# A change to a kernel

A Trainium2 kernel in Tile. Each change is traced through the code before it is run; then its result is given, and at the end why.

## The inputs

From the reference program:

~~~python
D_MODEL = 1024
BATCH = 1
SEQ = 2048
DEPTH = 1
CHUNK = 64
POOL_WIDTH = D_MODEL // 2
POOL_GROUPS = 4
POOL_GROUP_DIM = POOL_WIDTH // POOL_GROUPS
POOL_WINDOWS = (2, 4, 8, 16)
CONV_WIDTH = D_MODEL // 2
CONV_K = 31
D_FF = 4 * D_MODEL
IN_COLS = POOL_WIDTH + 2 * CONV_WIDTH + 2 * D_MODEL
EPS = 1e-6
kernel_name = "hybrid_pool_conformer_conv_gated_block"
_drawn_inputs = setup_inputs
def setup_inputs(seed: int = 0) -> dict:
    key = jax.random.key(seed)
    ks = jax.random.split(key, 20)
    L, D = DEPTH, D_MODEL
    nrm = lambda k, shape, fan_in: jax.random.normal(k, shape, jnp.float32) * (fan_in ** -0.5)
    gain = lambda k, shape: 1.0 + 0.05 * jax.random.normal(k, shape, jnp.float32)
    return {
        "x": jax.random.normal(ks[0], (BATCH, SEQ, D), jnp.float32),
        "norm_mix_pre": gain(ks[1], (L, D)),
        "w_in": nrm(ks[2], (L, D, IN_COLS), D),
        "pool_w": nrm(ks[3], (L, POOL_GROUPS, POOL_GROUP_DIM, POOL_GROUP_DIM), POOL_GROUP_DIM),
        "pool_scale": gain(ks[4], (L, POOL_WIDTH)),
        "w_pool_out": nrm(ks[5], (L, POOL_WIDTH, D), POOL_WIDTH),
        "conv_w": nrm(ks[6], (L, CONV_K, CONV_WIDTH), CONV_K),
        "conv_b": 0.02 * jax.random.normal(ks[7], (L, CONV_WIDTH), jnp.float32),
        "conv_ln_g": gain(ks[8], (L, CONV_WIDTH)),
        "conv_ln_b": 0.02 * jax.random.normal(ks[9], (L, CONV_WIDTH), jnp.float32),
        "w_conv_out": nrm(ks[10], (L, CONV_WIDTH, D), CONV_WIDTH),
        "w_o": nrm(ks[11], (L, D, D), D),
        "norm_mix_post": gain(ks[12], (L, D)),
        "norm_mlp_pre": gain(ks[13], (L, D)),
        "w_up": nrm(ks[14], (L, D, D_FF), D),
        "w_down": nrm(ks[15], (L, D_FF, D), D_FF),
        "norm_mlp_post": gain(ks[16], (L, D)),
    }
def setup_inputs(seed=0):
    import zlib
    import numpy as np
    out = dict(_drawn_inputs(seed))
    spreads = {}
    factors = {'conv_b': 3.583, 'conv_ln_b': 6.818}
    for name, (base, spread) in spreads.items():
        noise = np.random.default_rng([zlib.crc32(name.encode()), seed]).standard_normal(out[name].shape)
        drawn = base * np.exp(spread * noise) if base else spread * noise
        out[name] = __import__('jax').numpy.asarray(drawn.astype(out[name].dtype))
    for name, factor in factors.items():
        out[name] = (out[name] * factor).astype(out[name].dtype)
    return out
~~~

## The kernel

This version passes the check below.

~~~python
from contextlib import ExitStack
import concourse.bass as bass
import concourse.tile as tile
from concourse import mybir
from concourse._compat import with_exitstack
from concourse.masks import make_identity
F32 = mybir.dt.float32
F32R = mybir.dt.float32r
I32 = mybir.dt.int32
AF = mybir.ActivationFunctionType
ALU = mybir.AluOpType
NOSYNC = mybir.DependencyInfo(mybir.DependencyClass.NoSync, mybir.DependencyReason.SCHED_ONLY)
P = 128
D = 1024
SEQ = 2048
T = 512
NB = SEQ // T
DC = D // P
CW = 512
CC = CW // P
TAPS = 31
DFF = 4096
WINDOWS = (2, 4, 8, 16)
HALO = 16
EPS = 1e-6
AHEAD = 150
MAGIC = float(0x5F3759DF)
C_PRE = 0
C_PSC = 8
C_CB = 12
C_LG = 16
C_LB = 20
C_POST = 24
C_MPRE = 32
C_MPOST = 40
C_CNT = 48
C_CW = C_CNT + 4 * HALO
NCONST = C_CW + CC * TAPS
def f32(ap):
    return ap.bitcast(F32)
@with_exitstack
def block_kernel(
    ctx: ExitStack,
    tc: tile.TileContext,
    xt: bass.AP,
    w_in: bass.AP,
    w_pool: bass.AP,
    w_po: bass.AP,
    w_co: bass.AP,
    w_o: bass.AP,
    w_up: bass.AP,
    w_down: bass.AP,
    params: bass.AP,
    out: bass.AP,
):
    nc = tc.nc
    def pool(name, bufs, **kw):
        return ctx.enter_context(tc.tile_pool(name=name, bufs=bufs, **kw))
    PS = dict(space=bass.MemoryType.PSUM)
    p_const = pool("const", 1)
    p_a = pool("pa", 16)
    p_b = pool("pb", 16)
    p_x = pool("px", 16)
    p_acc = pool("pacc", 8)
    p_yz = pool("pyz", 9)
    p_tr = pool("ptr", 6)
    p_u = pool("pu", 2)
    p_s = pool("psc", 2)
    p_ss = pool("pss", 2)
    p_r = pool("prr", 2)
    p_dg = pool("pdg", 1)
    p_sm = pool("psm", 4)
    p_wr = pool("pwr", 2)
    p_wh = pool("pwh", 3)
    p_wl = pool("pwl", 3)
    ps_mm = pool("psmm", 5, **PS)
    ps_st = pool("psst", 1, **PS)
    ps_rb = pool("psrb", 2, **PS)
    seq = [0]
    def nm(s):
        seq[0] += 1
        return f"{s}_{seq[0]}"
    def mk(pl, tag, dt=F32, shape=(P, T)):
        return pl.tile(list(shape), dt, tag=tag, name=nm(tag))
    cst = p_const.tile([P, NCONST], F32, tag="cst", name="cst")
    nc.sync.dma_start(cst, params)
    ident = p_const.tile([P, P], F32, tag="ident", name="ident")
    make_identity(nc, ident)
    ones = p_const.tile([P, P], F32, tag="ones", name="ones")
    nc.gpsimd.memset(ones, 1.0)
    inv_d = p_const.tile([P, 1], F32, tag="invd", name="inv_d")
    nc.gpsimd.memset(inv_d, 1.0 / D)
    inv_c = p_const.tile([P, 1], F32, tag="invc", name="inv_c")
    nc.gpsimd.memset(inv_c, 1.0 / CW)
    mean_c = p_const.tile([P, P], F32, tag="meanc", name="mean_c")
    nc.gpsimd.memset(mean_c, 1.0 / CW)
    v = [p_const.tile([P, TAPS - 1 + T], F32, tag=f"v{c}", name=f"v{c}") for c in range(CC)]
    uh = [p_const.tile([P, HALO], F32, tag=f"uh{c}", name=f"uh{c}") for c in range(CC)]
    for c in range(CC):
        nc.gpsimd.memset(v[c][:, : TAPS - 1], 0.0)
        nc.gpsimd.memset(uh[c], 0.0)
    def col(i):
        return cst[:, i : i + 1]
    def load_w(src, n=D):
        with tc.high_priority(offset=AHEAD):
            raw = mk(p_wr, "wr", F32, (P, D))
            hi = mk(p_wh, "wh", F32R, (P, D))
            lo = mk(p_wl, "wl", F32R, (P, D))
            nc.sync.dma_start(raw[:, :n], src)
            nc.scalar.copy(hi[:, :n], raw[:, :n])
            nc.vector.tensor_tensor(lo[:, :n], raw[:, :n], f32(hi[:, :n]), op=ALU.subtract)
        return hi, lo
    def product(w, at, rhs, lab="mm", c0=0, c1=T):
        ps = ps_mm.tile([P, T], F32, tag="mm", name=nm(lab))
        n = len(rhs)
        order = [(0, k, p) for k in range(n - 1) for p in (0, 1)]
        order += [(1, k, 0) for k in range(n - 1)]
        order += [(0, n - 1, 0), (0, n - 1, 1), (1, n - 1, 0)]
        for i, (wp, k, xp) in enumerate(order):
            nc.tensor.matmul(
                ps[:, c0:c1],
                w[wp][:, (at + k) * P : (at + k + 1) * P],
                rhs[k][xp][:, c0:c1],
                start=(i == 0),
                stop=(i == len(order) - 1),
            )
        return ps[:, c0:c1]
    def split(src, pl, tag):
        hi = mk(pl, tag, F32R)
        lo = mk(pl, tag, F32R)
        nc.scalar.copy(hi, src)
        i = nc.vector.tensor_tensor(lo, src, f32(hi), op=ALU.subtract)
        return (hi, lo), i
    def add_square(ss, src, first):
        if first:
            nc.scalar.activation(ss, src, AF.Square)
        else:
            sq = mk(p_tr, "tr")
            nc.scalar.activation(sq, src, AF.Square)
            nc.vector.tensor_tensor(ss, ss, sq, op=ALU.add)
    def inv_rms(ss, inv_n):
        G = T // P
        st = mk(ps_st, "st", F32, (P, G))
        for g in range(G):
            nc.tensor.matmul(
                st[:, g : g + 1], ss[:, g * P : (g + 1) * P], inv_n, start=True, stop=True
            )
        a = mk(p_sm, "sa", F32, (P, G))
        nc.vector.tensor_scalar(a, st, EPS, None, op0=ALU.add)
        h = mk(p_sm, "sh", I32, (P, G))
        nc.vector.tensor_scalar(h, a.bitcast(I32), 1, None, op0=ALU.logical_shift_right)
        y = mk(p_sm, "sy", I32, (P, G))
        nc.vector.tensor_scalar(y, h, -1.0, MAGIC, op0=ALU.mult, op1=ALU.add)
        y = f32(y)
        for _ in range(3):
            t = mk(p_sm, "s1", F32, (P, G))
            nc.vector.tensor_tensor(t, y, y, op=ALU.mult)
            t2 = mk(p_sm, "s2", F32, (P, G))
            nc.vector.scalar_tensor_tensor(t2, t, -0.5, a, op0=ALU.mult, op1=ALU.mult)
            y2 = mk(p_sm, "sy", F32, (P, G))
            nc.vector.scalar_tensor_tensor(y2, t2, 1.5, y, op0=ALU.add, op1=ALU.mult)
            y = y2
        dg = mk(p_dg, "dg", F32)
        nc.vector.tensor_tensor(
            dg.rearrange("p (g q) -> p g q", g=G),
            ident.unsqueeze(1).to_broadcast([P, G, P]),
            y.unsqueeze(2).to_broadcast([P, G, P]),
            op=ALU.mult,
        )
        rb = mk(ps_rb, "rb")
        nc.tensor.matmul(rb, ones, dg, start=True, stop=True)
        return rb
    def load_x(b):
        x = []
        for c in range(DC):
            t = mk(p_x, "x")
            nc.sync.dma_start(t, xt[b, :, c * T : (c + 1) * T])
            x.append(t)
        return x
    def norm_in(x):
        ss = mk(p_ss, "ss")
        for c in range(DC):
            add_square(ss, x[c], c == 0)
        rb = inv_rms(ss, inv_d)
        r = mk(p_r, "r")
        nc.scalar.copy(r, rb)
        return r
    def normed(x, r, gain, pl, tag, after=None):
        h = []
        for c in range(DC):
            t = mk(p_tr, "tr")
            i = nc.vector.scalar_tensor_tensor(t, x[c], col(gain + c), r, op0=ALU.mult, op1=ALU.mult)
            if after is not None:
                tc.add_manual_dep(i.ins, after, NOSYNC, reason="slots")
            hc, _ = split(t, pl, tag)
            h.append(hc)
        return h
    def glu(h, first):
        for c in range(CC):
            if not first:
                nc.vector.tensor_copy(v[c][:, : TAPS - 1], v[c][:, T:])
            w = load_w(w_in[12 - CC + c])
            pg = product(w, 0, h, 'glug')
            sg = mk(p_tr, "tr")
            nc.scalar.activation(sg, pg, AF.Sigmoid)
            w = load_w(w_in[4 + c])
            pa = product(w, 0, h, 'glua')
            nc.vector.tensor_tensor(v[c][:, TAPS - 1 :], pa, sg, op=ALU.mult)
    def conv_steps(z):
        y = []
        for c in range(CC):
            acc = mk(p_yz, "yz")
            y.append(acc)
            for k in range(TAPS):
                wk = col(C_CW + c * TAPS + k)
                if k == 0:
                    nc.vector.tensor_scalar(
                        acc, v[c][:, :T], wk, col(C_CB + c), op0=ALU.mult, op1=ALU.add
                    )
                else:
                    nc.vector.scalar_tensor_tensor(
                        acc, v[c][:, k : k + T], wk, acc, op0=ALU.mult, op1=ALU.add
                    )
                yield
        sm = mk(p_ss, "ss")
        nc.vector.tensor_tensor(sm, y[0], y[1], op=ALU.add)
        for c in range(2, CC):
            nc.vector.tensor_tensor(sm, sm, y[c], op=ALU.add)
        mu = mk(ps_rb, "rb")
        nc.tensor.matmul(mu, mean_c, sm, start=True, stop=True)
        yield
        ss = mk(p_ss, "ss")
        for c in range(CC):
            nc.vector.tensor_tensor(y[c], y[c], mu, op=ALU.subtract)
            add_square(ss, y[c], c == 0)
            yield
        rb = inv_rms(ss, inv_c)
        yield
        for c in range(CC):
            nc.vector.tensor_tensor(y[c], y[c], rb, op=ALU.mult)
            sg = mk(p_tr, "tr")
            nc.scalar.activation(sg, y[c], AF.Sigmoid, scale=col(C_LG + c), bias=col(C_LB + c))
            ln = mk(p_tr, "tr")
            nc.scalar.activation(ln, y[c], AF.Identity, scale=col(C_LG + c), bias=col(C_LB + c))
            nc.vector.tensor_tensor(y[c], ln, sg, op=ALU.mult)
            zc, _ = split(y[c], p_yz, "yz")
            z.append(zc)
            yield
    def pooled(g, ps, first):
        w = WINDOWS[g]
        u = mk(p_u, "u", F32, (P, HALO + T))
        nc.vector.tensor_copy(u[:, :HALO], uh[g])
        nc.scalar.copy(u[:, HALO:], ps)
        nc.vector.tensor_copy(uh[g], u[:, T:])
        s, m = u, 1
        while m < w:
            lo = HALO - (w - 2 * m)
            s2 = mk(p_s, "s", F32, (P, HALO + T))
            nc.vector.tensor_tensor(
                s2[:, lo:], s[:, lo:], s[:, lo - m : HALO + T - m], op=ALU.add
            )
            s, m = s2, 2 * m
        if first:
            nc.vector.tensor_tensor(
                s[:, HALO : HALO + w],
                s[:, HALO : HALO + w],
                cst[:, C_CNT + g * HALO : C_CNT + g * HALO + w],
                op=ALU.mult,
            )
        t = mk(p_tr, "tr")
        nc.vector.scalar_tensor_tensor(
            t, s[:, HALO:], 1.0 / w, u[:, HALO:], op0=ALU.mult, op1=ALU.subtract
        )
        return t
    def mixer(b, h, z, pl, tag, bg):
        pw = load_w(w_pool, CW)
        pin = []
        for g in range(CC):
            ps = product(load_w(w_in[g]), 0, h, 'pool')
            t = pooled(g, ps, b == 0)
            pin.append(split(t, pl, tag)[0])
            bg(7)
        mixed = []
        ma = []
        def mix(g):
            ps = product(pw, g, [pin[g]], 'mix')
            hi, lo = mk(pl, tag, F32R), mk(pl, tag, F32R)
            nc.scalar.activation(hi, ps, AF.Copy, scale=col(C_PSC + g))
            nc.vector.scalar_tensor_tensor(
                lo, ps, col(C_PSC + g), f32(hi), op0=ALU.mult, op1=ALU.subtract
            )
            mixed.append((hi, lo))
        wpo = wco = None
        for m in range(DC):
            pg = product(load_w(w_in[12 + m]), 0, h, 'ga')
            if m == 0:
                for g in range(CC):
                    mix(g)
            sg = mk(p_tr, "tr")
            nc.scalar.activation(sg, pg, AF.Sigmoid)
            if m % 2 == 0:
                wpo = load_w(w_po[m // 2])
            pa = product(wpo, CC * (m % 2), mixed, 'A')
            t = mk(p_acc, "acc")
            nc.vector.tensor_tensor(t, pa, sg, op=ALU.mult)
            ma.append(t)
            bg(14)
        bg(1000)
        merged = []
        last = None
        for m in range(DC):
            pg = product(load_w(w_in[20 + m]), 0, h, 'gb')
            sg = mk(p_tr, "tr")
            nc.scalar.activation(sg, pg, AF.Sigmoid)
            if m % 2 == 0:
                wco = load_w(w_co[m // 2])
            pb = product(wco, CC * (m % 2), z, 'B')
            nc.vector.tensor_tensor(sg, pb, sg, op=ALU.mult)
            nc.vector.tensor_tensor(sg, sg, ma[m], op=ALU.add)
            hl, last = split(sg, pl, tag)
            merged.append(hl)
        return merged, last.ins.name
    def out_proj(merged):
        o = []
        ss = mk(p_ss, "ss")
        for m in range(DC):
            ps = product(load_w(w_o[m]), 0, merged, 'wo')
            t = mk(p_acc, "acc")
            nc.scalar.copy(t, ps)
            add_square(ss, ps, m == 0)
            o.append(t)
        return o, ss
    def residual(x, o, ss, gain):
        rb = inv_rms(ss, inv_d)
        for m in range(DC):
            nc.vector.scalar_tensor_tensor(o[m], o[m], col(gain + m), rb, op0=ALU.mult, op1=ALU.mult)
            nc.vector.tensor_tensor(x[m], x[m], o[m], op=ALU.add)
            yield m
    def mlp(h2, pl, tag, bg, at_end):
        acc = []
        ss = None
        name = None
        for q in range(4):
            f = []
            for j in range(8):
                ps = product(load_w(w_up[8 * q + j]), 0, h2, 'up')
                t = mk(p_tr, "tr")
                nc.scalar.activation(t, ps, AF.Relu)
                nc.scalar.activation(t, t, AF.Square)
                hl, last = split(t, pl, tag)
                name = last.ins.name
                f.append(hl)
                bg(3)
            if q == 3:
                at_end(name)
                ss = mk(p_ss, "ss")
            for m in range(DC):
                ps = product(load_w(w_down[8 * q + m]), 0, f, 'down')
                if q == 0:
                    t = mk(p_acc, "acc")
                    acc.append(t)
                    nc.scalar.copy(t, ps)
                else:
                    nc.vector.tensor_tensor(acc[m], acc[m], ps, op=ALU.add)
                if q == 3:
                    add_square(ss, acc[m], m == 0)
                bg(3)
        return acc, ss
    A, B = (p_a, "a"), (p_b, "b")
    x = load_x(0)
    r = norm_in(x)
    h = normed(x, r, C_PRE, *A)
    glu(h, True)
    z = []
    conv = conv_steps(z)
    def bg(n):
        for _ in range(n):
            if next(conv, 0) == 0:
                break
    for b in range(NB):
        z_now = z
        merged, name = mixer(b, h, z_now, *B, bg)
        if b + 1 < NB:
            xn = load_x(b + 1)
            rn = norm_in(xn)
            hg = normed(xn, rn, C_PRE, *A, after=name)
        o, ss = out_proj(merged)
        ss2 = mk(p_ss, "ss")
        for m in residual(x, o, ss, C_POST):
            add_square(ss2, x[m], m == 0)
        h2 = normed(x, inv_rms(ss2, inv_d), C_MPRE, *B)
        if b + 1 < NB:
            glu(hg, False)
            z = []
            conv = conv_steps(z)
        nxt = []
        def at_end(name):
            if b + 1 < NB:
                nxt.extend(normed(xn, rn, C_PRE, *B, after=name))
        acc, ss = mlp(h2, *A, bg, at_end)
        bg(1000)
        for m in residual(x, acc, ss, C_MPOST):
            nc.sync.dma_start(out[b, :, m * T : (m + 1) * T], x[m])
        if b + 1 < NB:
            x, h = xn, nxt
        A, B = B, A
def kernel(**inputs):
    import numpy as np
    import concourse.bacc as bacc
    from concourse.bass_utils import run_bass_kernel_spmd
    g = {k: np.asarray(a)[0] for k, a in inputs.items()}
    def tiles(w):
        k, m = w.shape
        return w.reshape(k // P, P, m // P, P).transpose(2, 1, 0, 3)
    def pairs(w):
        return tiles(w).reshape(4, 2, P, 4, P).transpose(0, 2, 1, 3, 4)
    def cols(w):
        return w.reshape(-1, P).T
    counts = np.stack(
        [w / np.minimum(np.arange(1, HALO + 1, dtype=np.float32), w) for w in WINDOWS]
    ).astype(np.float32)
    params = np.concatenate(
        [
            cols(g["norm_mix_pre"]),
            cols(g["pool_scale"]),
            cols(g["conv_b"]),
            cols(g["conv_ln_g"]),
            cols(g["conv_ln_b"]),
            cols(g["norm_mix_post"]),
            cols(g["norm_mlp_pre"]),
            cols(g["norm_mlp_post"]),
            np.broadcast_to(counts.reshape(1, -1), (P, 4 * HALO)),
            g["conv_w"].reshape(TAPS, CC, P).transpose(2, 1, 0).reshape(P, CC * TAPS),
        ],
        axis=1,
    )
    arrays = {
        "xt": g["x"].reshape(NB, T, DC, P).transpose(0, 3, 2, 1).reshape(NB, P, DC * T),
        "w_in": tiles(g["w_in"]).reshape(28, P, D),
        "w_pool": g["pool_w"].transpose(1, 0, 2).reshape(P, CW),
        "w_po": pairs(g["w_pool_out"]).reshape(4, P, D),
        "w_co": pairs(g["w_conv_out"]).reshape(4, P, D),
        "w_o": tiles(g["w_o"]).reshape(8, P, D),
        "w_up": tiles(g["w_up"]).reshape(32, P, D),
        "w_down": np.stack([tiles(w) for w in g["w_down"].reshape(4, D, D)]).reshape(32, P, D),
        "params": params,
    }
    arrays = {k: np.ascontiguousarray(a) for k, a in arrays.items()}
    nc = bacc.Bacc("TRN2", target_bir_lowering=False, num_devices=1)
    args = [nc.dram_tensor(k, a.shape, F32, kind="ExternalInput").ap() for k, a in arrays.items()]
    args.append(nc.dram_tensor("out", (NB, P, DC * T), F32, kind="ExternalOutput").ap())
    with tile.TileContext(nc) as tc:
        block_kernel(tc, *args)
    r = run_bass_kernel_spmd(nc, [arrays], core_ids=[0])
    y = np.asarray(r.results[0]["out"]).reshape(NB, P, DC, T)
    return y.transpose(0, 3, 2, 1).reshape(1, SEQ, D)
~~~

## The check

Each version is built for the chip and then run in the instruction-level simulator with its race detector on. The run must end, and the outputs must be finite and agree with the reference within bounds. A version can fail by a data race, a semaphore race, a deadlock, NaN or inf, wrong values, a read of memory that it has not written, or a refusal by the build. The simulator fills memory that was never written with NaN and refuses most reads of bytes that still belong to an earlier tile. Tile gives a tile its slot at its first write; tiles of one tag take their slots in the order in which the code first writes them, while other ready work may be reordered; a deadlock over slots is found when the kernel is built.

## Change 1, to the kernel above

~~~diff
--- before.py
+++ after.py
@@ -24,6 +24,7 @@
 HALO = 16
 EPS = 1e-6
 AHEAD = 150
+URGENT = 1000
 MAGIC = float(0x5F3759DF)
 C_PRE = 0
 C_PSC = 8
@@ -62,8 +63,9 @@
     p_b = pool("pb", 16)
     p_x = pool("px", 16)
     p_acc = pool("pacc", 8)
-    p_yz = pool("pyz", 9)
-    p_tr = pool("ptr", 6)
+    p_yz = pool("pyz", 8)
+    p_tr = pool("ptr", 5)
+    p_sg = pool("psg", 3)
     p_u = pool("pu", 2)
     p_s = pool("psc", 2)
     p_ss = pool("pss", 2)
@@ -139,6 +141,9 @@
             nc.scalar.activation(sq, src, AF.Square)
             nc.vector.tensor_tensor(ss, ss, sq, op=ALU.add)
     def inv_rms(ss, inv_n):
+        with tc.high_priority(offset=URGENT):
+            return inv_rms_(ss, inv_n)
+    def inv_rms_(ss, inv_n):
         G = T // P
         st = mk(ps_st, "st", F32, (P, G))
         for g in range(G):
@@ -201,7 +206,7 @@
                 nc.vector.tensor_copy(v[c][:, : TAPS - 1], v[c][:, T:])
             w = load_w(w_in[12 - CC + c])
             pg = product(w, 0, h, 'glug')
-            sg = mk(p_tr, "tr")
+            sg = mk(p_sg, "sg")
             nc.scalar.activation(sg, pg, AF.Sigmoid)
             w = load_w(w_in[4 + c])
             pa = product(w, 0, h, 'glua')
@@ -291,18 +296,25 @@
             )
             mixed.append((hi, lo))
         wpo = wco = None
-        for m in range(DC):
-            pg = product(load_w(w_in[12 + m]), 0, h, 'ga')
-            if m == 0:
+        sgs = {}
+        LAG = 2
+        for m in range(DC + LAG):
+            if m < DC:
+                pg = product(load_w(w_in[12 + m]), 0, h, "ga")
+                sg = mk(p_sg, "sg")
+                nc.scalar.activation(sg, pg, AF.Sigmoid)
+                sgs[m] = sg
+            if m == LAG - 1:
                 for g in range(CC):
                     mix(g)
-            sg = mk(p_tr, "tr")
-            nc.scalar.activation(sg, pg, AF.Sigmoid)
+            m -= LAG
+            if m < 0:
+                continue
             if m % 2 == 0:
                 wpo = load_w(w_po[m // 2])
-            pa = product(wpo, CC * (m % 2), mixed, 'A')
+            pa = product(wpo, CC * (m % 2), mixed, "A")
             t = mk(p_acc, "acc")
-            nc.vector.tensor_tensor(t, pa, sg, op=ALU.mult)
+            nc.vector.tensor_tensor(t, pa, sgs.pop(m), op=ALU.mult)
             ma.append(t)
             bg(14)
         bg(1000)
@@ -385,14 +397,14 @@
             rn = norm_in(xn)
             hg = normed(xn, rn, C_PRE, *A, after=name)
         o, ss = out_proj(merged)
+        if b + 1 < NB:
+            glu(hg, False)
+            z = []
+            conv = conv_steps(z)
         ss2 = mk(p_ss, "ss")
         for m in residual(x, o, ss, C_POST):
             add_square(ss2, x[m], m == 0)
         h2 = normed(x, inv_rms(ss2, inv_d), C_MPRE, *B)
-        if b + 1 < NB:
-            glu(hg, False)
-            z = []
-            conv = conv_steps(z)
         nxt = []
         def at_end(name):
             if b + 1 < NB:
~~~

### Trace

1. The hunks in order.
- `URGENT = 1000` is a new constant.
- Pools: `pyz` 9→8, `ptr` 6→5, new `psg` with 3 buffers (tag "sg", [128, 512] F32, 2048 bytes per partition).
- `inv_rms` wraps `inv_rms_` in `tc.high_priority`. It touches tags "st", "sa", "sh", "sy", "s1", "s2", "dg", "rb".
- `glu`: its `sg` moves from "tr" to "sg".
- `mixer`: the first loop runs 10 trips with LAG 2. The gate `sg` uses tag "sg", `mix(g)` comes at m == 1, and the A product trails by two.
- Main loop: `glu(hg, False)` and the new `conv_steps` move ahead of `residual`.

2. Names. `URGENT` is a module global read at call time. `inv_rms_` is defined before any call of `inv_rms` executes. `sgs[m]` is stored at trip m and popped at trip m+2 under the decremented m, and the `for` reassigns m afterwards. Trips 8 and 9 skip the store and pop 6 and 7. Every key is present once.

3. Does `high_priority` break an order? It changes priority only. Dependencies and the first-write order within each tag remain, so "st" with one buffer is still handed over after its reader `a`. This closes.

4. Tag "sg", three slots. In `mixer`, trip 0 writes sg0 and trip 1 writes sg1. Trip 2 writes sg2, then the multiply for A0 reads sg0. Trip 3 needs a fourth tile, and sg0 is released by that A0 multiply. A0 needs `mixed`, built at trip 1, and does not depend on sg3. Trip 7 has sg5, sg6, sg7 live, and sg4 was read at trip 6. In `glu`, each `sg` is read by the `v[c]` multiply of its own trip. Three slots suffice.

5. Do the weights jam with `pw` held longer? Tags "wh" and "wl" have three slots each. `pw` occupies one from its load until `mix(3)`, now past `w_in[12]` and `w_in[13]`. The other loads rotate over two slots, each released by its own product. From trip 2, `wpo` is held over two trips beside one `w_in` weight per trip. Three suffice.

6. PSUM. Tag "mm" has five buffers. Each `pg` is read by its sigmoid and released without waiting on the lagged product, so the lag pins no bank. The pools total 5+1+2 = 8 banks, as before.

7. Tag "tr", five slots. The conv tail writes `sg` and `ln` for one c, both read by `nc.vector.tensor_tensor(y[c], ln, sg, op=ALU.mult)`. The 'gb' loop holds one `sg` until its split; `normed` and `mlp` hold one `t` until its split. These chains are sequential, and no group of six has to live together.

8. Tag "yz", eight slots: is the ninth spare? `conv_steps` allocates `acc = mk(p_yz, "yz")` four times, and all four stay live because the mean and `sm` need every `y[c]`. The last loop then runs `zc, _ = split(y[c], p_yz, "yz")`, two more tiles per c. The first writes come in the order y0 y1 y2 y3, z0hi z0lo, z1hi z1lo, z2hi z2lo, z3hi z3lo: twelve tiles, all from this tag.

9. The slots by hand, b = 0.
- y0–y3 take four.
- c = 0: z0hi and z0lo make six. `split` then ends the use of y0: live y1 y2 y3 + 2 = 5.
- c = 1: z1hi, z1lo make 7. y1 ends: 6.
- c = 2: z2hi, z2lo make 8. y2 ends: y3 + 6 = 7.
- c = 3: `nc.scalar.copy(hi, src)` gives z3hi its slot: 8 live, namely y3, six z tiles, z3hi.
- Then `nc.vector.tensor_tensor(lo, src, f32(hi), op=ALU.subtract)` makes the first write of z3lo. It needs a ninth slot.

10. Can one of those eight be freed first? y3 is read as `src` by this very subtract, so its release follows the instruction that wants the slot. z3hi is read by it too. The z0–z2 tiles are read by `pb = product(wco, CC * (m % 2), z, 'B')`, and their last reader is the product at m = 7. `product` reads `rhs[k][xp]` for all four k and both parts for the hi weights, so each 'B' product also reads z3lo. The m = 7 product therefore cannot finish before z3lo is written.

The cycle is: z3lo waits for a slot, the slot waits for 'B' or for the subtract itself, and both wait for z3lo. Could an earlier block's tiles matter? In block 0 none exist. Could another order help? The first-write order of the tag is fixed, and moving a z tile earlier only makes more tiles live. Nine was the exact minimum.

11. Main loop move. The previous convolution was drained no later than the `bg(1000)` in `mixer`, so its reads of `v` were emitted before `glu(hg, False)` overwrites it, and Tile tracks the overlap. `hg` sits in the A pool with 16 tiles, all read by `glu` before `mlp` writes A's `f`. `o` occupies eight "acc" slots, which `glu` does not touch. "ss" holds `out_proj`'s `ss`, then `ss2`; the new conv generator has not started. This closes.

12. Space, in bytes per partition.
- pa, pb, px 98304; acc 16384; yz 16384; tr 10240; sg 6144: 147456.
- u and s 8448, ss 4096, r 4096, dg 2048: 166144.
- Weights 32768: 198912.
- Constants 944+512+512+4+4+512+8672+256 = 11416: 210328.
- sm 20×16 = 320: 210648.

The Trainium skill's SBUF page gives 224 − 16 KiB, or about 208 KiB, leaving about 2,200 bytes. Rounding each tile to 32 bytes adds about 430, which still fits. A coarser rounding of the many small tiles could use up that margin, so a small doubt about space stays.

13. The forecast: the scheduler finds no slot for z3lo in block 0, on every ordering, and the build reports a deadlock. The lag, the moved `glu` and the priorities hold. A space refusal is only a remote alternative.

Verdict before the run: it deadlocks (chance of passing: 3 in 100).

### Result

The version deadlocked.

~~~text
DeadlockException: Deadlock detected!
Tile x_1186_6318 (needed by I-6319, InstDMACopy from kernel.py::182) is waiting for a slot of tag 'x' of pool 'px' (bufs=16); all of that tag's slots are held by x_1_146, x_2_148, x_335_1824, x_336_1826, x_337_1828, x_338_1830, x_339_1832, x_340_1834, x_341_1836, x_342_1838, x_3_150, x_4_152, x_5_154, x_6_156, x_7_158, x_8_160.
Tile u_1011_5373 (needed by I-5374, InstTensorCopy from kernel.py::257) is waiting for a slot of tag 'u' of pool 'pu' (bufs=2); all of that tag's slots are held by u_1001_5328, u_992_5285.
Tile yz_258_1381 (needed by I-1383, InstTensorTensor from kernel.py::134) is waiting for a slot of tag 'yz' of pool 'pyz' (bufs=8); all of that tag's slots are held by yz_207_1174, yz_245_1350, yz_246_1351, yz_249_1360, yz_250_1361, yz_253_1370, yz_254_1371, yz_257_1380.
Tile wh_309_1663 (needed by I-1666, InstTensorCopy from kernel.py::112) is waiting for a slot of tag 'wh' of pool 'pwh' (bufs=3); all of that tag's slots are held by wh_265_1418, wh_284_1528, wh_303_1638.
Tile wr_321_1747 (needed by I-1750, InstDMACopy from kernel.py::111) is waiting for a slot of tag 'wr' of pool 'pwr' (bufs=2); all of that tag's slots are held by wr_308_1662, wr_316_1714.
If the tiles on a line above must be live at the same time, raise bufs= for their tag or give some of them another tag.
  line 464, in kernel: with tile.TileContext(nc) as tc:
~~~

## Trying a fix

Steps 8 to 10 found it: yz_258 is z3lo, and the eight holders are y3 (yz_207), z0 to z2 (yz_245 to yz_254) and z3hi (yz_257). A repair needs a ninth slot; tag "tr" can pay its 2048 bytes.

~~~diff
--- before.py
+++ after.py
@@ -64,6 +64,6 @@
     p_x = pool("px", 16)
     p_acc = pool("pacc", 8)
-    p_yz = pool("pyz", 8)
-    p_tr = pool("ptr", 5)
+    p_yz = pool("pyz", 9)
+    p_tr = pool("ptr", 4)
     p_sg = pool("psg", 3)
     p_u = pool("pu", 2)
~~~

Nine slots hold y3 and all eight z tiles. Adding a buffer alone gives 212696 bytes, and about 424 of padding would pass about 212,800; taking one from "tr" keeps the failing version's 210648. In program order at most two "tr" tiles live together, sg and ln of a conv step, so four suffice. The "sg" count of three holds. An unprinted space reservation or a hidden fault in the moved glu remains a small risk. Chance of passing: 93 in 100.

The patched version passed the check.

The run confirms that nine "yz" slots close the deadlock, that four "tr" slots suffice, and that the space fits; the patched version was not run on a chip. The patch takes back the lowered "yz" count, takes one more buffer from "tr" and keeps the rest of the change. With one "tr" buffer fewer, a "tr" tile may have to wait for the release of an earlier one. No run tested either count alone.

## Why change 1 failed

A tile takes its slot at its first write, as the stated check says, and returns it only after its last access, as Tile's releases work. Tag "yz" must therefore hold nine tiles at the first write of z3lo: y3, which that write still reads, and all eight z tiles. Before the change `p_yz = pool("pyz", 9)` met that need exactly.

On a chip. The build stops while the instructions are being ordered, so no program exists and nothing reaches a chip.

The trace in hindsight. The forecast was right, and for the right cause; steps 8 to 10 decided it. The doubt about space in step 12 is settled for that total: the patched version moves one buffer from "tr" to "yz", keeps 210648 bytes and passes. It also keeps the lag, the three "sg" slots, the moved `glu` and the priorities, so the closures in steps 3 to 6 and 11 hold there, and step 7 holds even with four "tr" buffers. The trace did not foresee the other stalled tags, which the message lists without ranking. The patched version keeps the counts of "x", "u", "wh" and "wr" and passes, so those stalls followed from the one on "yz".

To carry over. When a change lowers `bufs` on a tag, count the tiles of that tag that are live at each first write, the new tile and any source that the instruction still reads included, and compare the largest count with the new number. Where a tag holds both the sources and the lasting outputs of a split, look first at the last output.
